# A change to a kernel

A Trainium2 kernel in Tile. Each change is traced through the code before it is run; then its result is given, and at the end why.

## The inputs

From the reference program:

~~~python
D_MODEL = 1024
BATCH = 1
SEQ = 256
DEPTH = 2
CHUNK = 64
QBLOCK = 64
N_EVEN = (DEPTH + 1) // 2
N_ODD = DEPTH // 2
A_HEADS = 8
A_HEAD_DIM = 64
A_WIDTH = A_HEADS * A_HEAD_DIM
IDX_HEADS = 16
IDX_DIM = 64
TOPK_MAX = 256
REL_BUCKETS = 32
REL_MAX_DIST = 128
B_GROUPS = 8
B_GROUP_DIM = 64
B_WIDTH = B_GROUPS * B_GROUP_DIM
B_CHUNK = 128
C_HEADS = 8
C_KEY_DIM = 128
C_VAL_DIM = 128
C_WIDTH = C_HEADS * C_VAL_DIM
D_FF = 2816
CONV_WIDTH = 3
EPS = 1e-6
AB_SPLITS = (A_WIDTH, A_WIDTH, A_WIDTH, IDX_HEADS * IDX_DIM, IDX_DIM, IDX_HEADS, B_WIDTH, B_WIDTH)
AB_IN = sum(AB_SPLITS)
C_SPLITS = (C_HEADS * C_KEY_DIM, C_HEADS * C_KEY_DIM, C_WIDTH, C_WIDTH)
C_IN = sum(C_SPLITS)
F32 = jnp.float32
DEPTH_2 = 1
DELTA_HEAD_DIM = 128
DELTA_WIDTH = D_MODEL // 2
N_DELTA_HEADS = DELTA_WIDTH // DELTA_HEAD_DIM
SHORT_CONV = 5
POOL_WINDOWS = (2, 4, 8, 16)
N_POOL_GROUPS = len(POOL_WINDOWS)
POOL_WIDTH = D_MODEL - DELTA_WIDTH
POOL_GROUP_DIM = POOL_WIDTH // N_POOL_GROUPS
def setup_inputs(seed=0):
    out = dict(first_inputs(seed))
    for name, value in second_inputs(seed + 1).items():
        if name != "x":
            out[name + "_2"] = value
    return out
def setup_inputs(seed=0):
    import zlib
    import numpy as np
    out = dict(_drawn_inputs(seed))
    spreads = {}
    factors = {'ab_b_s': 4.099,
     'norm_mix_w_2': 3.061,
     'head_norm_w_2': 6.738,
     'pool_scale_2': 3.982,
     'norm_ffn_w_2': 4.169,
     'norm_final_w_2': 2.833}
    for name, (base, spread) in spreads.items():
        noise = np.random.default_rng([zlib.crc32(name.encode()), seed]).standard_normal(out[name].shape)
        drawn = base * np.exp(spread * noise) if base else spread * noise
        out[name] = __import__('jax').numpy.asarray(drawn.astype(out[name].dtype))
    for name, factor in factors.items():
        out[name] = (out[name] * factor).astype(out[name].dtype)
    return out
~~~

## The kernel

This version passes the check below. Parts that the changes do not touch are left out, as marked.

~~~python
from contextlib import ExitStack
import numpy as np
import concourse.bass as bass
import concourse.tile as tile
from concourse import mybir
F32 = mybir.dt.float32
F32R = mybir.dt.float32r
U8 = mybir.dt.uint8
AF = mybir.ActivationFunctionType
OP = mybir.AluOpType
AX = mybir.AxisListType
PSUM = bass.MemoryType.PSUM
DRAM = bass.MemoryType.DRAM
D = 1024
S = 256
# ... lines 16 to 20 left out
NE = 16
CAP = 32
# ... lines 23 to 51 left out
class Kernel:
    def __init__(self, ctx, tc, I, out, dbg=None, stop=99):
        self.tc, self.nc, self.I, self.out, self.dbg, self.stop = tc, tc.nc, I, out, dbg, stop
# ... lines 55 to 57 left out
        self.sm = tp(name="sm", bufs=2)
# ... lines 59 to 67 left out
    def acc(self):
        return self.psA.tile([128, 512], F32, name="acc")
    def mm(self):
        return self.psM.tile([128, 512], F32, name="mm")
# ... lines 72 to 77 left out
    def row_bc(self, src_row, n, parts=128):
        return bass.AP(tensor=src_row.tensor, offset=src_row.offset, ap=[[0, parts], [1, n]])
    def gains(self, more=1):
        I = self.I
        rows = (I["mix_norm"][0:1, :], I["ffn_norm"][0:1, :], I["mix_norm"][1:2, :], I["ffn_norm"][1:2, :],
                I["final_norm"].rearrange("(a b) -> a b", a=1), I["norm_mix_w_2"], I["norm_ffn_w_2"],
                I["norm_final_w_2"].rearrange("(a b) -> a b", a=1))
        while len(self.gain_rows) < min(self.gain_at + 1 + more, len(rows)):
            g = self.gain.tile([128, D], F32, name="gain")
            self.load(g, self.row_bc(rows[len(self.gain_rows)], D))
            self.gain_rows.append(g)
        self.gain_at += 1
        return self.gain_rows[self.gain_at - 1]
# ... lines 91 to 93 left out
        I, u = self.I, []
# ... lines 95 to 144 left out
    def prepare(self):
        b, k0, k1, c0, c1 = self.units[self.pos + len(self.ready)]
# ... lines 147 to 175 left out
        self.nc.vector.tensor_tensor(l, src, h.bitcast(F32), op=OP.subtract)
# ... lines 177 to 181 left out
    def formB(self, ps, x):
        wh, wl = self.take(8, 128)
        xh, xl = x
        mm = self.nc.tensor.matmul
# ... lines 186 to 197 left out
    def formA(self, ps, x, k0, first, last, final=False):
# ... lines 199 to 221 left out
    def transposes(self, parts, ident=None, bank=None):
        p = self.tp() if bank is None else bank
        for i, a in enumerate(parts):
            n, m = a.shape[0], a.shape[1]
            self.nc.tensor.transpose(p[:m, i * 128:i * 128 + n], a, (ident or self.ident)[:n, :n])
        return p
# ... lines 228 to 241 left out
    def squares(self, t, c, hs, junk, gain=None):
        nc, gp, sm = self.nc, self.nc.gpsimd, self.sm
        two = gain is not None
        m = [sm.tile([128, 1], F32, name=f"m{t}{i}", bufs=2) for i in range(1 + two)]
        if two:
            hg = self.half(t, c)
# ... lines 248 to 277 left out
    def normT(self, g, i=0, between=()):
        xn = [self.spl.tile([128, D], F32, name="xn", bufs=2) for _ in range(2)]
# ... lines 280 to 309 left out
        for n, (c, k0) in enumerate(segs):
# ... lines 311 to 341 left out
        nc, I, per = self.nc, self.I, self.per
# ... lines 343 to 352 left out
    def params(self, pool):
        nc, I, per = self.nc, self.I, self.per
# ... lines 355 to 371 left out
        self.rw = per.tile([128, 8, NE], F32, name="rw")
# ... lines 373 to 394 left out
        nc, I = self.nc, self.I
# ... lines 396 to 405 left out
    def lower_bounds(self):
        nc, sm, lb = self.nc, self.sm, self.lb
# ... lines 408 to 416 left out
        self.ca = ca = sm.tile([128, 2, 8], F32, name="ca", bufs=1)
        nc.vector.tensor_scalar(ca[:, 0], lb[:, 0], -0.5, 0.5, op0=OP.mult, op1=OP.add)
        nc.vector.tensor_tensor(ca[:, 1], lb[:, 0], ca[:, 0], op=OP.add)
    def mixer_ab(self):
        nc, I, sm = self.nc, self.I, self.sm
        with ExitStack() as st:
            sp = st.enter_context(self.tc.tile_pool(name="s1", bufs=1))
            wk = st.enter_context(self.tc.tile_pool(name="s1w", bufs=2))
            b8 = lambda: sp.tile([128, 8, S], F32, name="b8", bufs=4)
            g0 = self.gains(0)
            self.preload(5)
            relb = sm.tile([32, 8], F32, name="relb", bufs=1)
# ... lines 429 to 436 left out
            for t in range(2):
                for c in range(2):
                    self.squares(t, c, self.half(t, c), self.acc())
# ... lines 440 to 446 left out
            p = self.mm()
            self.formB(p[:, :S], x)
            bt = self.mm()
# ... lines 450 to 452 left out
            nc.scalar.copy(bs, bt[:8, :384])
# ... lines 454 to 459 left out
            nc.scalar.copy(kiw, p[:80, :S])
            tiw = sp.tile([128, 2, 16], F32, name="tiw")
            tik = sp.tile([128, 2, 64], F32, name="tik")
            ssk = sm.tile([128, 2], F32, name="ssk", bufs=1)
            dup = sp.tile([128, 2, 2, 64], F32, name="dup")
            ikT = sp.tile([128, S], F32, name="ikT")
            bias = b8()
            bsT = sm.tile([128, 8], F32, name="bsT", bufs=1)
            def index_keys():
# ... lines 469 to 472 left out
                for t in range(2):
                    nc.scalar.activation(dup[:, t, 0, :], tik[:, t, :], AF.Square, accum_out=ssk[:, t:t + 1])
# ... lines 475 to 479 left out
            def index_keys_turned():
                p = self.transposes([dup[:, t].rearrange("p d c -> p (d c)") for t in range(2)])
                nc.scalar.copy(ikT, p[:, :S])
            def bias_part(i):
                p = self.tp()
                nc.tensor.matmul(p, self.flip, brev[:, 2 * i:2 * i + 2, :], start=True, stop=True)
                nc.scalar.copy(bias[:, 2 * i:2 * i + 2, :], p.rearrange("p (a c) -> p a c", a=2))
            def spatial(i):
                if i < 2:
                    p = self.transposes([ws[:, 4 * i + j, :] for j in range(4)])
                    nc.scalar.copy(wsT[:, 4 * i:4 * i + 4, :], p.rearrange("p (a c) -> p a c", a=4))
# ... lines 491 to 494 left out
            def pairs(dst, scale=1.0):
                hold = []
                def step(m):
                    if m % 2 == 0:
                        hold.append(self.mm())
# ... lines 500 to 512 left out
            def scores(t, h0, per):
                W = 128 * (t + 1)
                pp = [self.tp(), self.tp()]
                for i in range(per):
                    for e in range(2):
                        h = h0 + 2 * i + e
                        r = slice(64 * e, 64 * e + 64)
                        nc.tensor.matmul(pp[e][:, i * W:(i + 1) * W], iqT[r, h // 2, t * 128:(t + 1) * 128], ikT[r, :W],
                                         start=True, stop=True)
                for e in range(2):
                    rl = wk.tile([128, 512], F32, name="rl")
# ... lines 524 to 533 left out
            def select(t, rounds):
                W = 128 * (t + 1)
                for i in rounds:
                    m8 = sm.tile([128, 8], F32, name="m8")
                    nc.vector.max(m8, score[t])
                    nc.vector.match_replace(score[t], m8, score[t], GONE)
                if rounds[-1] == 7:
                    nc.vector.tensor_scalar(score[t], score[t], GONE, NEG, op0=OP.not_equal, op1=OP.mult)
                    nc.gpsimd.tensor_tensor(bp[t], bias[:, :, S - W:], score[t][:, None, :].to_broadcast([128, 8, W]),
# ... lines 543 to 547 left out
            pr, pT, mx, den = {}, {}, {}, {}
            def logits(t, h0, per):
                W = 128 * (t + 1)
                if h0 == 0:
                    pr[t], mx[t] = b8(), sm.tile([128, 8], F32, name="mx")
                pp = [self.tp(), self.tp()]
                for i in range(per):
                    for e in range(2):
                        h = h0 + 2 * i + e
                        r = slice(64 * e, 64 * e + 64)
                        nc.tensor.matmul(pp[e][:, i * W:(i + 1) * W], qT[r, h // 2, t * 128:(t + 1) * 128],
                                         kT[r, h // 2, :W], start=True, stop=True)
                for e in range(2):
                    for i in range(per):
                        h = h0 + 2 * i + e
                        nc.vector.tensor_tensor_reduce(out=pr[t][:, h, :W], in0=pp[e][:, i * W:(i + 1) * W],
                                                       in1=bp[t][:, h, :], op0=OP.add, op1=OP.max, scale=1.0,
                                                       scalar=GONE, accum_out=mx[t][:, h:h + 1])
                if h0 + 2 * per == 8:
                    nc.vector.tensor_scalar(mx[t], mx[t], -1.0, None, op0=OP.mult)
                    den[t] = sm.tile([128, 8], F32, name="den")
            def expo(t, hs):
                W = 128 * (t + 1)
                for h in hs:
                    nc.scalar.activation(pr[t][:, h, :W], pr[t][:, h, :W], AF.Exp, bias=mx[t][:, h:h + 1],
                                         accum_out=den[t][:, h:h + 1])
            def share(t, q):
                W = 128 * (t + 1)
                a = slice(4 * q, 4 * q + 4)
                nc.vector.reciprocal(den[t][:, a], den[t][:, a])
                for h in range(4 * q, 4 * q + 4):
                    d = den[t][:, h:h + 1]
                    nc.vector.tensor_scalar(pr[t][:, h, :W], pr[t][:, h, :W], d, None, op0=OP.mult)
            def turn(t, q):
                if q == 0:
                    pT[t] = b8()
                for kt in range(t + 1):
                    p = self.transposes([pr[t][:, 4 * q + j, kt * 128:(kt + 1) * 128] for j in range(4)])
                    nc.scalar.copy(pT[t].rearrange("p h (k c) -> p k h c", k=2)[:, kt, 4 * q:4 * q + 4, :],
                                   p.rearrange("p (a c) -> p a c", a=4))
            def values(t):
                o = self.tp()
                for h in range(8):
                    r = slice(64 * (h % 2), 64 * (h % 2) + 64)
# ... lines 592 to 594 left out
                cs = slice(t * 128, (t + 1) * 128)
                self.split_x(ya[0][:, :, cs], ya[1][:, :, cs], o.rearrange("p (a c) -> p a c", a=4))
            def v_done(ps):
                for t in range(2):
                    nc.scalar.copy(vt[:, t, :], ps[t])
            gv = self.spl.tile([128, D], F32, name="xn", bufs=2).rearrange("p (t c) -> p t c", t=2)
            gu = self.spl.tile([128, D], F32, name="xn", bufs=2).rearrange("p (t c) -> p t c", t=2)
            def gv_done(ps):
                rr = []
                for t in range(2):
                    nc.scalar.activation(gv[:, t, :], ps[t], AF.Gelu_apprx_tanh)
                    ss = sm.tile([128, 1], F32, name="ss")
                    sqj = wk.tile([128, 512], F32, name="rl")
                    nc.scalar.activation(sqj, gv[:, t, :], AF.Square, accum_out=ss)
                    rr.append(self.rstd(ss, 1.0 / 512, 1))
# ... lines 610 to 615 left out
            def mix(q):
                p = self.mm()
# ... lines 618 to 621 left out
                mixed.append(p)
            def gate():
                both = sp.tile([128, 2, 4, 2 * 128], F32R, name="yb")
                yb.extend([both[:, 0], both[:, 1]])
                for t in range(2):
                    p = self.transposes([gu[:, t, j * 128:(j + 1) * 128] for j in range(4)])
                    cs = slice(t * 128, (t + 1) * 128)
# ... lines 629 to 637 left out
            held = []
            main = pairs(qT, 0.125) + pairs(kT) + self.formA_steps(x, v_done)
            main += self.formA_steps(x, held.append) + self.formA_steps(x, held.append)
            self.along(main, {
                0: ((scores, 1, 0, 2),), 1: ((scores, 1, 4, 2),), 2: ((scores, 1, 8, 2),), 3: ((scores, 1, 12, 2), (low, nc.gpsimd)),
                4: ((select, 1, (0, 1, 2, 3)),), 5: ((select, 1, (4, 5, 6, 7)), (scores, 0, 0, 4)), 6: ((scores, 0, 8, 4),),
                7: ((select, 0, (0, 1, 2, 3)),), 8: ((logits, 1, 0, 2), (select, 0, (4, 5))),
                9: ((logits, 1, 4, 2), (select, 0, (6, 7)), (low, nc.vector)), 10: ((expo, 1, range(4)), (logits, 0, 0, 4)),
# ... lines 646 to 648 left out
            gv_done(held[0])
            gu_done(held[1])
# ... lines 651 to 656 left out
    def ffn(self, l):
        nc, I, sm = self.nc, self.I, self.sm
        wu, wd = I["ffn_w_up"][l], I["ffn_w_down"][l]
        with ExitStack() as st:
            wk = st.enter_context(self.tc.tile_pool(name=f"fw{l}", bufs=3))
            g = self.gains()
            cw = self.cw[l]
            ps = [[self.acc() for _ in range(2)] for _ in range(2)]
# ... lines 665 to 669 left out
            def conv(p, yi, ch):
                nc.scalar.activation(yi, p, AF.Identity, scale=cw[:, 2, ch:ch + 1], bias=cw[:, 3, ch:ch + 1])
# ... lines 672 to 675 left out
            def low(yy):
                gh = wk.tile([128, S], F32R, name="gh")
                gl = wk.tile([128, S], F32R, name="gl")
                self.split_x(gh, gl, yy[:, 0, :])
                return gh, gl
            def down(j, gg):
                wh, wl = [a[:, 0, :].rearrange("p (c n) -> p c n", c=2) for a in self.take(1, D, j == NJ - 1)]
# ... lines 683 to 691 left out
            for j in range(NJ + 1):
                if j < NJ:
                    pa, pb = self.mm(), self.tp()
# ... lines 695 to 697 left out
                if j < NJ:
                    yy = wk.tile([128, 2, S], F32, name="yy")
# ... lines 700 to 710 left out
            gain = self.gains() if l else None
            for t in range(2):
                for c in range(2):
                    self.squares(t, c, ps[c][t], self.mm(), gain)
            self.sums = ps
        self.dump(f"h{2 + 2 * l}", self.h.rearrange("p a b -> p (a b)"))
    def mixer_c(self):
        nc, I, sm = self.nc, self.I, self.sm
        with ExitStack() as st:
            sp = st.enter_context(self.tc.tile_pool(name="s3", bufs=1))
            wk = st.enter_context(self.tc.tile_pool(name="s3w", bufs=2))
            g = self.gains()
            gco, rst = self.gco, self.crow[:, 64:64 + S]
            at = sp.tile([128, 8, 2, 128], F32, name="at")
# ... lines 725 to 727 left out
            for t in range(2):
                for c in range(2):
                    nc.scalar.copy(self.half(t, c), self.sums[c][t])
# ... lines 731 to 734 left out
            iv = sp.tile([128, 2, D], F32, name="iv")
            gt = sp.tile([128, 2, D], F32, name="gt")
            two = lambda p: p.rearrange("p (a c) -> p a c", a=2)
            def f_done(m, p):
                nc.scalar.activation(kk[:, m - 1:m + 1, :], two(p), AF.Tanh, scale=0.5)
                for mm in (m - 1, m):
                    nc.vector.tensor_scalar(kk[:, mm, :], kk[:, mm, :], ca[:, 0, mm:mm + 1], ca[:, 1, mm:mm + 1],
                                            op0=OP.mult, op1=OP.add)
            def q_done(m, p):
                th = wk.tile([128, 512], F32, name="X", bufs=6)
                nc.scalar.activation(th, p, AF.Tanh, scale=0.5)
                nc.vector.scalar_tensor_tensor(qq[:, m - 1:m + 1, :], two(th), 1.0, two(p), op0=OP.add, op1=OP.mult)
            def pairs(done):
                hold = []
                def step(m):
                    if m % 2 == 0:
                        hold.append(self.mm())
# ... lines 752 to 756 left out
            def i_done(c):
                def f(ps):
                    for t in range(2):
                        nc.scalar.copy(iv[:, t, c * 512:(c + 1) * 512], ps[t])
                return f
            def gate_done(c):
                def f(ps):
                    for t in range(2):
                        gts = gt[:, t, c * 512:(c + 1) * 512]
                        nc.scalar.activation(gts, ps[t], AF.Tanh, scale=0.5)
                        nc.vector.scalar_tensor_tensor(gts, gts, 1.0, ps[t], op0=OP.add, op1=OP.mult)
# ... lines 768 to 770 left out
            def heads(hp):
                hs = slice(2 * hp, 2 * hp + 2)
# ... lines 773 to 776 left out
            def level(hp, li):
# ... lines 778 to 781 left out
                x2 = wk.tile([128, 512], F32, name="X", bufs=6)
                Xv, bv = cut(two(x2)), cut(b2)
                def differences():
                    ref = bv[:, :, hf - 1:hf].to_broadcast([128, 512 // B, hf])
                    nc.vector.tensor_tensor(Xv[:, :, :hf], ref, bv[:, :, :hf], op=OP.subtract)
                    nc.gpsimd.tensor_tensor(Xv[:, :, hf:], bv[:, :, hf:], ref, op=OP.subtract)
                def decay():
                    nc.scalar.activation(x2, x2, AF.Exp)
# ... lines 790 to 793 left out
            def products(hp, a, b, mask):
                p = self.tp()
                for i in range(2):
                    for t in range(2):
                        ts = slice(t * 128, (t + 1) * 128)
                        nc.tensor.matmul(four(p)[:, 2 * i + t, :], a[:, i, ts], b[:, i, ts], start=True, stop=True)
                nc.vector.copy_predicated(at[:, 2 * hp:2 * hp + 2].rearrange("p h t c -> p (h t) c"),
                                          self.levels[:, mask:mask + 1, :].to_broadcast([128, 4, 128]), four(p))
            def chunk_ends(hp):
                b2, k2, q2 = heads(hp)
                KE = two(wk.tile([128, 512], F32, name="X", bufs=6))
                QE = two(wk.tile([128, 512], F32, name="X", bufs=6))
                eb = sm.tile([128, 8, 1], F32, name="eb")
# ... lines 807 to 809 left out
                def differences():
                    nc.vector.tensor_tensor(c64(KE), last.to_broadcast([128, 8, 64]), c64(b2), op=OP.subtract)
                def decay():
                    nc.scalar.activation(KE, KE, AF.Exp)
                    nc.scalar.activation(QE, b2, AF.Exp)
                    nc.scalar.activation(eb, last, AF.Exp)
# ... lines 816 to 827 left out
            def tiles(hp):
# ... lines 829 to 832 left out
                nc.scalar.copy(ax[:, 2 * hp:2 * hp + 2, :], two(p[:, :256]))
            y = self.chunks(sp, "yT", 8)
            O = {}
            def outputs(hp):
                p = self.tp()
                for t in range(2):
                    for i in range(2):
                        h = 2 * hp + i
                        hc = slice(h * 128, (h + 1) * 128)
# ... lines 842 to 847 left out
                sso = sm.tile([128, 4], F32, name="sso4")
                ov = self.spl.tile([128, D], F32, name="xn", bufs=2)[:, :512]
                for j in range(4):
                    nc.scalar.activation(four(ov)[:, j, :], four(p)[:, j, :], AF.Square, accum_out=sso[:, j:j + 1])
# ... lines 852 to 894 left out
    def norm_norm(self):
        g2 = self.gains()
        self.rate_h = [self.r[0, t] for t in range(2)]
        return self.normT(g2, 1)
    def mixer_d(self):
        nc, I, sm = self.nc, self.I, self.sm
        with ExitStack() as st:
            sp = st.enter_context(self.tc.tile_pool(name="s5", bufs=1))
            wk = st.enter_context(self.tc.tile_pool(name="s5w", bufs=2))
            dp = self.x_stack.enter_context(self.tc.tile_pool(name="s5d", bufs=1, side="right"))
# ... lines 905 to 920 left out
            def qkv(first, dst):
                def silu(m):
                    d2 = dst[0][:, m:m + 2, :]
                    th = wk.tile([128, 2, S], F32, name="W1", bufs=3)
                    nc.scalar.activation(th, d2, AF.Tanh, scale=0.5)
                    nc.vector.scalar_tensor_tensor(d2, th, 1.0, d2, op0=OP.add, op1=OP.mult)
                def step(m):
                    if m == 0:
                        dst.append(sp.tile([128, 4, S], F32, name="kT") if first == 4 else dp.tile([128, 4, S], F32, name="vT"))
                    if m < 4:
                        p = self.mm()
# ... lines 932 to 939 left out
            def to_tokens(src, dst, t):
                p = self.transposes([src[:, h, t * 128:(t + 1) * 128] for h in range(4)])
                nc.scalar.copy(dst[:, t], four(p))
            c8 = lambda n: sm.tile([128, 2, 2, 4], F32, name=n, bufs=1)
# ... lines 944 to 949 left out
            def rates(i):
                if i == 0:
                    p = self.mm()
                    self.formB(p[:, :S], x)
                    nc.scalar.copy(abT, p[:16, :S])
                elif i == 1:
# ... lines 956 to 958 left out
                    nc.vector.tensor_tensor(xa, ab[:, :, :, 0, :], dtb[:, None, :, :].to_broadcast([128, 2, 2, 4]), op=OP.add)
                    nc.vector.tensor_scalar(ax, xa, -1.0, None, op0=OP.mult)
                    nc.vector.tensor_tensor(ax, ax, xa, op=OP.max)
                    nc.scalar.activation(nea, nea, AF.Exp)
                    nc.scalar.activation(bet, ab[:, :, :, 1, :], AF.Tanh, scale=0.5)
                elif i == 2:
                    nc.scalar.activation(ee, ax, AF.Exp, scale=-1.0)
# ... lines 966 to 971 left out
                    nc.gpsimd.tensor_tensor(ax, ee, ax, op=OP.subtract)
                    nc.gpsimd.tensor_scalar(xa, xa, 0.0, None, op0=OP.max)
                elif i == 3:
                    nc.scalar.activation(ln, uu, AF.Ln)
                    nc.vector.reciprocal(uu, uu)
# ... lines 977 to 979 left out
                    nc.gpsimd.tensor_tensor(gg, ln, nea[:, None, :, :].to_broadcast([128, 2, 2, 4]), op=OP.mult)
                else:
# ... lines 982 to 985 left out
                    nc.scalar.activation(eg, G, AF.Exp)
# ... lines 987 to 990 left out
            ssk = sm.tile([128, 8], F32, name="ssk8", bufs=1)
            def keys(i):
                if i < 2:
                    to_tokens(kT[0], kt, i)
                    sq = wk.tile([128, 4, 128], F32, name="ov")
                    nc.scalar.activation(sq, kt[:, i], AF.Square)
                    nc.vector.tensor_reduce(ssk[:, 4 * i:4 * i + 4], sq, axis=AX.X, op=OP.add)
                elif i == 2:
                    rk = self.rstd(ssk, 0.25, 8)
                    nc.gpsimd.tensor_scalar(rk, rk, 0.5, None, op0=OP.mult)
                    for t, e in ((0, nc.vector), (1, nc.gpsimd)):
                        e.tensor_tensor(kt[:, t], kt[:, t], rk[:, 4 * t:4 * t + 4, None].to_broadcast([128, 4, 128]), op=OP.mult)
                else:
                    t = i - 3
                    p = self.transposes([kt[:, t, h, :] for h in range(4)])
                    nc.scalar.copy(kT[0][:, :, t * 128:(t + 1) * 128], four(p))
            eye4 = self.ident[:, None, :].to_broadcast([128, 4, 128])
            lvl = lambda i: self.levels[:, i:i + 1, :].to_broadcast([128, 4, 128])
            m4 = lambda a: a[:, None, :].to_broadcast([128, 4, 128])
# ... lines 1010 to 1015 left out
            def decays(n):
                d, t = g = groups[n]
                p = self.transposes([G[:, d, t, h:h + 1].to_broadcast([128, 128]) for h in range(4)])
                Cn[g], DT[g] = t4(dp, f"Cn{n}"), t4(sp, f"DT{n}")
                nc.vector.tensor_tensor(DT[g], four(p), G[:, d, t, :, None].to_broadcast([128, 4, 128]), op=OP.subtract)
                nc.gpsimd.tensor_tensor(Cn[g], DT[g], m4(self.mask_cs[d]), op=OP.add)
                if d == t:
                    e = 127 if d == 0 else 0
                    nc.vector.tensor_tensor(kdc[:, d, :], four(p)[:, :, e], G[:, d, t, :], op=OP.subtract)
                    nc.scalar.activation(kdc[:, d, :], kdc[:, d, :], AF.Exp)
                else:
                    qdec[d] = t4(sp, f"qdec{d}")
                    nc.scalar.activation(qdec[d], four(p), AF.Exp)
            def exps(n):
                nc.scalar.activation(Cn[groups[n]], Cn[groups[n]], AF.Exp, scale=-1.0)
            def late_decays(n):
                d, t = g = groups[n]
                nc.gpsimd.tensor_tensor(DT[g], DT[g], m4(self.mask_sc[d]), op=OP.add)
                nc.scalar.activation(DT[g], DT[g], AF.Exp)
            def products(t):
                PK[t] = self.acc()
# ... lines 1037 to 1046 left out
            def turned(n):
                g = groups[n]
                p = self.transposes([T[g][:, h, :] for h in range(4)])
                nc.scalar.copy(U[g], four(p))
            W1 = {}
            def product(a, b):
                p = self.acc()
# ... lines 1054 to 1057 left out
            def level(n):
                li, g = 1 + n // 4, groups[n % 4]
                d, t = g
                def first():
                    W1[g] = wk.tile([128, 4, 128], F32, name="W1", bufs=3)
                    nc.scalar.copy(W1[g], four(product(Cn[g], U[g])))
# ... lines 1064 to 1066 left out
                def third():
                    if li < 6:
                        p = self.transposes([U[g][:, h, :] for h in range(4)])
                        nc.scalar.copy(T[g], four(p))
# ... lines 1071 to 1073 left out
                    nc.vector.tensor_tensor(vb[g], vt[:, t], hbet[:, t, d, :, None].to_broadcast([128, 4, 128]), op=OP.mult)
                    by = kdc[:, d, :, None] if d == t else eg[:, d, t, :, None]
                    nc.gpsimd.tensor_tensor(kd[g], kt[:, t], by.to_broadcast([128, 4, 128]), op=OP.mult)
                return first, second, third
            sc = sm.tile([128, 8], F32, name="sc8", bufs=1)
            def queries(i):
                if i == 0:
                    qs = self.spl.tile([128, D], F32, name="xn", bufs=2).rearrange("p (a b) -> p a b", a=4)
                    nc.gpsimd.tensor_tensor(qs, qT[0], qT[0], op=OP.mult)
                    qT.append(qs)
                elif i > 1:
# ... lines 1085 to 1087 left out
                    p = self.acc()
# ... lines 1089 to 1093 left out
                else:
# ... lines 1095 to 1099 left out
                    sq = sm.tile([128, 8], F32, name="sq8", bufs=1)
# ... lines 1101 to 1105 left out
            def pool_load(gi):
                p = self.mm()
                self.formB(p[:, :S], x)
                buf = self.spl.tile([128, D], F32, name="xn", bufs=2)
                nc.gpsimd.memset(buf[:, 0:16], 0.0)
                nc.gpsimd.memset(buf[:, 272:280], 0.0)
                nc.scalar.copy(buf[:, 16:272], p[:, :S])
                pool[gi] = buf
            def pool_sum(gi):
                buf = pool[gi]
                cur, first, step, i = buf[:, :280], 0, 1, 1
                while step < 2 << gi:
# ... lines 1118 to 1122 left out
            def pool_mean(gi):
                up, cur = pool[gi]
                pm = t4(wk, "De").rearrange("p h c -> p (h c)")[:, :S]
                nc.vector.scalar_tensor_tensor(pm, cur[:, :S], 1.0 / (2 << gi), up, op0=OP.mult, op1=OP.subtract)
                for e, c0 in enumerate((0, S - 8)):
                    pe = pm[:, c0:c0 + 8]
                    nc.gpsimd.tensor_tensor(pe, cur[:, c0:c0 + 8], inv[:, gi, e, :], op=OP.mult)
                    nc.gpsimd.tensor_tensor(pe, pe, up[:, c0:c0 + 8], op=OP.subtract)
                pool[gi] = pm
            def pool_out(gi):
                pp = self.acc()[:, :S]
# ... lines 1134 to 1136 left out
            def pool_low(gi):
                nc.vector.scalar_tensor_tensor(yP[1][:, gi, :], pool[gi], psc[:, gi:gi + 1], yP[0][:, gi, :].bitcast(F32),
                                               op0=OP.mult, op1=OP.subtract)
# ... lines 1140 to 1144 left out
            def start(d):
                g, o = (d, d), (d, 1 - d)
                p = into(self.tp(), U[g], vb[g])
                vn[g] = t4(wk, "De")
                nc.scalar.copy(vn[g], p)
                p = into(self.mm(), kd[o], U[o])
                wT[d] = wk.tile([128, 4, 128], F32, name="W1", bufs=3)
                nc.vector.tensor_scalar(wT[d], p, -1.0, None, op0=OP.mult)
            def state(d):
                p = into(self.tp() if d else self.mm(), kd[d, d], vn[d, d])
                st1[d] = t4(wk, "st1")
                (nc.scalar.copy if d else nc.vector.tensor_copy)(st1[d], p)
            def fresh(d):
                o = (d, 1 - d)
                p = self.tp() if d else self.mm()
                for h in range(4):
                    hc = slice(h * 128, (h + 1) * 128)
                    nc.tensor.matmul(p[:, hc], U[o][:, h, :], vb[o][:, h, :], start=True, stop=False)
                    nc.tensor.matmul(p[:, hc], wT[d][:, h, :], st1[d][:, h, :], start=False, stop=True)
                vn[o] = wk.tile([128, 4, 128], F32, name="W1", bufs=3)
                nc.scalar.copy(vn[o], four(p))
            def outputs(t):
                p = self.mm()
                d = 1 - t
                for h in range(4):
                    hc = slice(h * 128, (h + 1) * 128)
# ... lines 1171 to 1173 left out
                sso = sm.tile([128, 4], F32, name="sso4")
                ov[t] = wk.tile([128, 512], F32, name="ov")
                for h in range(4):
                    nc.scalar.activation(four(ov[t])[:, h, :], four(p)[:, h, :], AF.Square, scale=sc[:, 4 * t + h:4 * t + h + 1],
                                         accum_out=sso[:, h:h + 1])
# ... lines 1179 to 1186 left out
            def outputs_turned(t):
                if t == 0:
                    y.extend(self.spl.tile([128, D], F32R, name="xn", bufs=2).rearrange("p (k c) -> p k c", k=4) for _ in range(2))
                p = self.transposes([ov[t][:, h * 128:(h + 1) * 128] for h in range(4)])
                cs = slice(t * 128, (t + 1) * 128)
                self.split_x(y[0][:, :, cs], y[1][:, :, cs], four(p))
            gz = []
            def z_done(ps):
                gz.append(sp.tile([128, 2, 512], F32, name="kT"))
# ... lines 1196 to 1217 left out
            dense = [lambda: [to_tokens(vT[0], vt, t) for t in range(2)]]
            for n in range(5):
                dense.append(qs[n])
                if n < 4:
                    dense.append(call(late_decays, n))
            self.weave(lv[:24], dense + [call(queries, i) for i in (2, 3, 0, 1)])
            for f in lv[24:]:
                f()
            out = self.out_steps({0: y, 4: yP}, ((0, 4), (1, 4), (0, 0), (1, 0)))
            def experts():
                self.x_stack.close()
                for b, *_ in self.units:
                    if "v" not in b:
                        self.fetch(b)
                raw2 = self.ctx.enter_context(self.tc.tile_pool(name="raw2", bufs=self.RAW2, side="right"))
                self.expert_plan()
                self.slots += [self.rawp] * 2 + [raw2] * self.RAW2
                self.expert_ahead(len(self.slots))
            self.along(self.formA_steps(x, z_done) + out, {
                0: ((start, 0),), 1: ((start, 1),), 2: ((state, 0), (state, 1)), 3: ((fresh, 0), (fresh, 1), (experts,)),
                4: ((outputs, 0),), 5: ((outputs, 1),), 6: ((outputs_turned, 0),), 7: ((outputs_turned, 1),)})
        self.rate_h = None
        self.dump("h6", self.h.rearrange("p a b -> p (a b)"))
    def expert_plan(self):
        wg, wu, wd = [self.I[f"expert_w_{n}_2"][0] for n in ("gate", "up", "down")]
        src = []
        for e in range(NE):
            for w in (wg, wu):
                src += [w[e, k * 128:(k + 1) * 128, :] for k in range(8)]
            v = wd[e].rearrange("(cb j p) c -> j p cb c", cb=4, j=4)
            if e < NE - 1:
                src += [v[j, :, 2 * i:2 * i + 2, :] for j in range(4) for i in range(2)]
            else:
                src += [v[j, :, :, c * 512:(c + 1) * 512] for c in range(2) for j in range(4)]
        self.src, self.slots, self.blocks, self.used = src, [], [], 0
    def expert_ahead(self, n):
        while len(self.blocks) < min(n, len(self.src)):
            src = self.src[len(self.blocks)]
            v = self.slots[len(self.blocks) % len(self.slots)].tile([128, 2048], F32, name="w")
            if len(src.shape) == 3:
                v = v.rearrange("p (a c) -> p a c", a=src.shape[1])
            self.load(v, src)
            self.blocks.append(v)
    def expert_block(self, use):
        use(self.blocks[self.used])
        self.used += 1
        self.expert_ahead(self.used + len(self.slots))
    def moe(self):
        nc, I, sm = self.nc, self.I, self.sm
        slots, ahead, block = self.slots, self.expert_ahead, self.expert_block
        with ExitStack() as st:
# ... lines 1269 to 1300 stand in the diff
            nc.vector.tensor_copy(wkt, p[:NE, :S])
            for _ in range(CAP // 8):
                m8 = sm.tile([NE, 8], F32, name="m8e")
                nc.vector.max(m8, wkt)
                nc.vector.match_replace(wkt, m8, wkt, GONE)
            nc.vector.tensor_scalar(wkt, wkt, GONE, None, op0=OP.is_equal)
# ... lines 1307 to 1335 stand in the diff
                pg = []
                hg = wk.tile([128, 512], F32, name="hg", bufs=1)
                for i in range(2):
                    p = self.mm()
                    def project(v, k):
                        for cb in range(4):
# ... lines 1342 to 1358 stand in the diff
                        nc.vector.tensor_tensor(hg, hg, p, op=OP.mult)
                p = self.transposes([hg[:, j * 128:(j + 1) * 128] for j in range(4)])
                hT = wk.tile([128, 4, 128], F32, name="hT", bufs=1)
                nc.scalar.copy(hT, p.rearrange("p (j c) -> p j c", j=4))
                py = [self.mm(), self.tp()]
                def down(v, j, i, c):
                    h = hT[:, j, i * 32:(i + 1) * 32]
                    nc.tensor.matmul(py[c][32 * i:32 * i + 32, :], h, v, start=j == 0, stop=j == 3)
                def back(c):
# ... lines 1368 to 1374 stand in the diff
                            block(lambda v: [down(v[:, u, c * 512:(c + 1) * 512], j, 2 * i + u, c)
                                             for c in range(2) for u in range(2)])
                    for c in range(2):
                        back(c)
                else:
                    for c in range(2):
                        for j in range(4):
                            block(lambda v: [down(v[:, i, :], j, i, c) for i in range(4)])
                        back(c)
                        for t in range(2):
                            self.add_h(t, c, acc[t][c])
            for e in range(NE):
# ... lines 1387 to 1392 stand in the diff
    RAW2, RAW3 = 6, 6
    def run(self):
        self.ctx.enter_context(self.tc.manual_schedule())
        self.ahead = 3
        self.low = self.nc.vector
        self.plan()
        self.setup()
        with ExitStack() as st:
            self.spl = st.enter_context(self.tc.tile_pool(name="spl", bufs=4))
            self.x_stack = st.enter_context(ExitStack())
            self.xtp = self.x_stack.enter_context(self.tc.tile_pool(name="xtp", bufs=1, side="right"))
            self.mixer_ab()
            if self.stop <= 1:
                return
            self.late = st.enter_context(self.tc.tile_pool(name="late", bufs=1))
            self.ffn(0)
            if self.stop <= 2:
                return
            self.mixer_c()
            if self.stop <= 3:
                return
            self.ffn(1)
            if self.stop <= 4:
                return
            self.mixer_d()
            if self.stop <= 5:
                return
        self.moe()
_NAMES = (
    "x", "rel_bias", "hgrn_lb", "mix_norm", "ffn_norm", "final_norm", "ab_w_in", "ab_idx_k_norm", "ab_gmlp_norm",
    "ab_w_s", "ab_b_s", "ab_w_out", "c_w_in", "c_out_norm", "c_w_out", "ffn_w_up", "ffn_conv_w", "ffn_conv_b",
    "ffn_w_down", "norm_mix_w_2", "w_in_2", "conv_w_2", "a_log_fwd_2", "dt_bias_fwd_2", "a_log_bwd_2",
# ... lines 1425 to 1427 left out
def kernel(**inputs):
# ... lines 1429 to 1437 left out
    out = nc.dram_tensor("out_0_dram", (1, S, D), F32, kind="ExternalOutput").ap()
# ... lines 1439 to 1443 left out
~~~

## The check

Each version is built for the chip and then run in the instruction-level simulator with its race detector on. The run must end, and the outputs must be finite and agree with the reference within bounds. A version can fail by a data race, a semaphore race, a deadlock, NaN or inf, wrong values, a read of memory that it has not written, or a refusal by the build. The simulator fills memory that was never written with NaN and refuses most reads of bytes that still belong to an earlier tile. Tile gives a tile its slot at its first write; tiles of one tag take their slots in the order in which the code first writes them, while other ready work may be reordered; a deadlock over slots is found when the kernel is built. The race detector takes semaphore waits and drains, with what follows from them, as order. Queue order serves between TensorE's matmuls and transposes, except in the row-tile case below; on another engine it does not order a compute instruction's write after an earlier compute instruction's read, whatever the distance. It also counts as data races, when nothing orders them, two engines on one PSUM bank and 32-partition quadrant, reads included; two matmuls from different row tiles of one tiling mode into one bank and quadrant; and two Pool instructions in which different Q7 cores both read or both write the same 16 partitions, the cores being counted from each operand's start partition. A wait on an engine's compute instruction covers its earlier compute instructions. Most reads of SBUF or PSUM bytes last written under another tensor's name are refused, padding included.

## Change 1, to the kernel above

~~~diff
--- before.py
+++ after.py
@@ -1269,32 +1269,38 @@
             sp = st.enter_context(self.tc.tile_pool(name="s6", bufs=1))
             wk = st.enter_context(self.tc.tile_pool(name="s6w", bufs=2))
             pr = sp.tile([128, 2, NE], F32, name="pr")
-            oh = sp.tile([128, 2, NE, CAP], F32R, name="oh")
-            parts = sp.tile([128, 2, 2, D], F32R, name="sct")
+            oh = sp.tile([128, 2, NE, CAP], F32, name="oh")
+            xgT = sp.tile([128, 8, 512], F32, name="xgT")
             raw3 = st.enter_context(self.tc.tile_pool(name="raw3", bufs=self.RAW3))
             slots += [self.rawp] * 3 + [raw3] * self.RAW3
             g = self.gains()
-            gfin = self.gains()
+            xnT = raw3.tile([128, 2048], F32, name="w").rearrange("p (k c) -> p k c", k=8)
+            xn = raw3.tile([128, 2048], F32, name="w").rearrange("p (t c) -> p t c", t=2)
             ahead(len(slots))
             rw, iot = self.rw, self.crow[:, None, 64 + S:]
-            room = sp.tile([128, 2, 2048], F32, name="xgT")
-            xnT, xn = room[:, 0].rearrange("p (k c) -> p k c", k=8), room[:, 1].rearrange("p (t c) -> p t c", t=2)
+            logits = [self.mm(), self.mm()]
+            def router(t, k0):
+                for k in range(k0, k0 + 4):
+                    nc.tensor.matmul(logits[t][:, :NE], xnT[:, k, t * 128:(t + 1) * 128], rw[:, k, :], start=k == 0,
+                                     stop=k == 7)
+            def softmax(t):
+                p = logits[t][:, :NE]
+                nmx = sm.tile([128, 1], F32, name="nmx1")
+                nc.vector.tensor_reduce(nmx, p, axis=AX.X, op=OP.max, negate=True)
+                den = sm.tile([128, 1], F32, name="den1")
+                nc.scalar.activation(pr[:, t, :], p, AF.Exp, bias=nmx, accum_out=den)
+                nc.vector.reciprocal(den, den)
+                nc.vector.tensor_scalar(pr[:, t, :], pr[:, t, :], den, None, op0=OP.mult)
             for t, q in self.norm(g, [xn[:, t, :] for t in range(2)]):
+                if t and q:
+                    router(0, 0)
                 p = self.transposes([xn[:, t, (4 * q + j) * 128:(4 * q + j + 1) * 128] for j in range(4)])
                 nc.scalar.copy(xnT[:, 4 * q:4 * q + 4, t * 128:(t + 1) * 128], p.rearrange("p (j c) -> p j c", j=4))
-            for t in range(2):
-                p = self.mm()
-                for k in range(8):
-                    nc.tensor.matmul(p[:, :NE], xnT[:, k, t * 128:(t + 1) * 128], rw[:, k, :], start=k == 0, stop=k == 7)
-                nmx = sm.tile([128, 1], F32, name="nmx1")
-                nc.vector.tensor_reduce(nmx, p[:, :NE], axis=AX.X, op=OP.max, negate=True)
-                den = sm.tile([128, 1], F32, name="den1")
-                nc.scalar.activation(pr[:, t, :], p[:, :NE], AF.Exp, bias=nmx, accum_out=den)
-                nc.vector.reciprocal(den, den)
-                nc.vector.tensor_scalar(pr[:, t, :], pr[:, t, :], den, None, op0=OP.mult)
-            for t in range(2):
-                nc.scalar.copy(parts[:, 0, t, :], xn[:, t, :])
-                nc.gpsimd.tensor_tensor(parts[:, 1, t, :], xn[:, t, :], parts[:, 0, t, :].bitcast(F32), op=OP.subtract)
+            router(0, 4)
+            router(1, 0)
+            softmax(0)
+            router(1, 4)
+            softmax(1)
             p = self.transposes([pr[:, 0, :], pr[:, 1, :]])
             both = wk.tile([128, 2, S], F32, name="yv")
             wkt, cnt = both[:NE, 0], both[:NE, 1]
@@ -1307,29 +1313,40 @@
             nc.vector.tensor_tensor_scan(cnt, wkt, wkt, 0.0, OP.add, OP.max)
             nc.vector.tensor_tensor(cnt, cnt, wkt, op=OP.mult)
             p = self.transposes([cnt[:, :128], cnt[:, 128:]])
-            slot = wk.tile([128, 512], F32, name="hg", bufs=1)[:, :2 * NE].rearrange("p (t e) -> p t e", t=2)
+            slot = sm.tile([128, 2, NE], F32, name="slot", bufs=1)
             nc.vector.tensor_copy(slot, p.rearrange("p (t c) -> p t c", t=4)[:, :2, :NE])
-            for t in range(2):
-                nc.vector.tensor_tensor(oh[:, t], iot.to_broadcast([128, NE, CAP]),
-                                        slot[:, t, :, None].to_broadcast([128, NE, CAP]), op=OP.is_equal)
-            xgT = sp.tile([128, 8, 512], F32, name="xgT")
-            def gather(k):
+            def chosen(e0, e1):
+                for t in range(2):
+                    n = e1 - e0
+                    nc.vector.tensor_tensor(oh[:, t, e0:e1], iot.to_broadcast([128, n, CAP]),
+                                            slot[:, t, e0:e1, None].to_broadcast([128, n, CAP]), op=OP.is_equal)
+            def gather(k, e0, e1, p):
+                for t in range(2):
+                    nc.tensor.matmul(p, xn[:, t, k * 128:(k + 1) * 128], oh[:, t, e0:e1].rearrange("p e c -> p (e c)"),
+                                     start=t == 0, stop=t == 1)
+            def gather_first(k0):
                 p = self.acc()
-                kc = slice(k * 128, (k + 1) * 128)
+                for i in range(4):
+                    gather(k0 + i, 0, 4, p[:, i * 128:(i + 1) * 128])
+                for c, f in ((0, nc.vector.tensor_copy), (2, nc.scalar.copy)):
+                    f(xgT[:, k0 + c:k0 + c + 2, :128], p.rearrange("p (k c) -> p k c", k=4)[:, c:c + 2, :])
+            def gather_rest(k):
+                p = self.acc()
+                gather(k, 4, NE, p[:, :384])
+                (nc.scalar.copy if k % 2 else nc.vector.tensor_copy)(xgT[:, k, 128:], p[:, :384])
+            chosen(0, 4)
+            gather_first(0)
+            chosen(4, NE)
+            gather_first(4)
+            def scatter_rows(e):
+                rp = wk.tile([128, 2, 4, CAP], F32, name="rp")
                 for t in range(2):
-                    o = oh[:, t].rearrange("p e c -> p (e c)")
-                    nc.tensor.matmul(p, parts[:, 0, t, kc], o, start=t == 0, stop=False)
-                    nc.tensor.matmul(p, parts[:, 1, t, kc], o, start=False, stop=t == 1)
-                (nc.scalar.copy if k % 2 else nc.vector.tensor_copy)(xgT[:, k, :], p)
-            sct = []
-            def scatter_rows(t, e0):
-                rp = wk.tile([128, 4, 4, CAP], F32, name="yv")
-                src = oh[:, t, e0:e0 + 4, :].bitcast(F32)
-                for e in range(4):
-                    nc.vector.tensor_scalar(rp[:, e], src[:, e:e + 1, :].to_broadcast([128, 4, CAP]),
-                                            pr[:, t, e0 + e:e0 + e + 1], None, op0=OP.mult)
-                p = self.transposes([rp[:, e].rearrange("p r c -> p (r c)") for e in range(4)])
-                nc.scalar.copy(sct[0][:, t, e0:e0 + 4, :], p.rearrange("p (e c) -> p e c", e=4))
+                    nc.vector.tensor_scalar(rp[:, t], oh[:, t, e:e + 1, :].to_broadcast([128, 4, CAP]), pr[:, t, e:e + 1],
+                                            None, op0=OP.mult)
+                p = self.transposes([rp[:, t].rearrange("p r c -> p (r c)") for t in range(2)])
+                sct = wk.tile([128, 2, 128], F32, name="sct")
+                nc.scalar.copy(sct, p[:, :S].rearrange("p (t c) -> p t c", t=2))
+                return sct
             acc = []
             def expert(e):
                 x = lambda k: xgT[:, k, e * CAP:(e + 1) * CAP]
@@ -1342,17 +1359,13 @@
                             nc.tensor.matmul(p[32 * cb:32 * cb + 32, :], x(k), v[:, cb * 512:(cb + 1) * 512], start=k == 0,
                                              stop=k == 7)
                     for k in range(8):
+                        block(lambda v: project(v, k))
                         if e == 0 and i == 0:
-                            for u in ((0, 1) if k == 0 else (k + 1,)):
-                                if u < 8:
-                                    gather(u)
-                        block(lambda v: project(v, k))
-                    if e == 0 and i == 0:
-                        sct.append(sp.tile([128, 2, NE, 128], F32, name="sct"))
-                        acc.extend([self.acc(), self.acc()] for _ in range(2))
-                        for e0 in range(0, NE, 4):
-                            for t in range(2):
-                                scatter_rows(t, e0)
+                            gather_rest(k)
+                    if i == 0:
+                        sct = scatter_rows(e)
+                        if e == 0:
+                            acc.extend([self.acc(), self.acc()] for _ in range(2))
                     if i == 0:
                         nc.scalar.activation(hg, p, AF.Silu)
                     else:
@@ -1368,7 +1381,7 @@
                     yv = wk.tile([128, 512], F32, name="yv")
                     (nc.scalar.copy if c else nc.vector.tensor_copy)(yv, py[c])
                     for t in range(2):
-                        nc.tensor.matmul(acc[t][c], sct[0][:, t, e, :], yv, start=e == 0, stop=e == NE - 1)
+                        nc.tensor.matmul(acc[t][c], sct[:, t, :], yv, start=e == 0, stop=e == NE - 1)
                 if e < NE - 1:
                     for j in range(4):
                         for i in range(2):
@@ -1387,6 +1400,7 @@
                 expert(e)
             self.dump("h7", self.h.rearrange("p a b -> p (a b)"))
             fin = [xgT[:, 2 * t:2 * t + 2, :].rearrange("p a b -> p (a b)") for t in range(2)]
+            gfin = self.gains()
             for t, q in self.norm(gfin, fin):
                 if q == 1:
                     self.load(self.out[0, t * 128:(t + 1) * 128, :], fin[t])
~~~

### Trace

1. The diff in order.
 - Hunk 1a: `oh` becomes F32, `parts` goes, and `xgT` moves up into `sp`. `room` goes. `xnT` and `xn` become two `raw3` tiles of name "w" and shape [128, 2048]. `gfin = self.gains()` leaves this place.
 - Hunk 1b: the router matmuls are cut into `router(t, k0)` over two `mm` banks, with a `softmax(t)` function. The F32R split of `xn` is removed.
 - Hunk 2a: `slot` moves from `wk` "hg" to `sm`. `chosen` replaces the loop that wrote `oh`, and `gather(k, e0, e1, p)` with `gather_first` and `gather_rest` replaces the old `gather(k)`.
 - Hunk 2b: `scatter_rows(e)` makes a per-expert `sct` from `wk` "rp" and "sct".
 - Hunk 3: the order in `expert`: `block` first, then `gather_rest(k)` for expert 0.
 - Hunk 4: `back` reads the new `sct`. Hunk 5: `gfin` is fetched at the end.

2. The "w" tag of `raw3`. The pool is opened with `bufs=self.RAW3`, and the class has `RAW2, RAW3 = 6, 6`, so the tag has six slots. Its users are now `xnT`, `xn`, and every weight block whose `slots` entry is `raw3`. The tile names agree: `raw3.tile([128, 2048], F32, name="w")` in the new lines, and `.tile([128, 2048], F32, name="w")` in `expert_ahead`. The default tag is the name, so all share the six slots.

3. Which blocks fall into `raw3`. In `experts`, `self.slots += [self.rawp] * 2 + [raw2] * self.RAW2` gives 8 entries, and `expert_ahead(8)` loads blocks 0 to 7. In `moe`, `slots` is the same list, and `slots += [self.rawp] * 3 + [raw3] * self.RAW3` extends it in place to 17. Then `ahead(len(slots))` loops from `len(self.blocks)` = 8 to 16. Index 8 % 17 = 8 is `rawp`, as are 9 and 10; indices 11, 12, 13, 14, 15, 16 are `raw3`. That is six weight tiles, exactly the pool's size.

4. Question: who gets the six slots first, `xnT`/`xn` or blocks 11 to 16? The `tile()` calls of `xnT` and `xn` stand before `ahead(len(slots))`, but a slot is given at the first write. `ahead` writes each block at `self.load(v, src)`, within that call. The first write of `xn` comes later, in `for t, q in self.norm(g, [xn[:, t, :] for t in range(2)])`. The first write of `xnT` comes later still, in `nc.scalar.copy(xnT[:, 4 * q:4 * q + 4, ...`. No printed line between the two `tile()` calls and `ahead` writes either one. So the order of first writes is block 11, 12, 13, 14, 15, 16, `xn`, `xnT`; tiles of one tag keep that order. The body of `load` is left out; it is the call that fills the block from DRAM.

5. Question: can one of the blocks 11 to 16 be released before `xn` is written? In `src`, expert 0 has 16 gate and up blocks (0 to 7 gate, 8 to 15 up) and then the down blocks from 16. Block 11 is the up block k = 3, block 15 the up block k = 7, block 16 the first down block. Each is read only through `expert_block`, in the order 0, 1, 2, and so on. Block 11's reader is `nc.tensor.matmul(p[32 * cb:32 * cb + 32, :], x(k), v[...]`, with `x(k)` = `xgT[:, k, e * CAP:(e + 1) * CAP]`.

6. What that reader needs: `xgT[:, k, :128]` is written in `gather_first`, from a matmul with `xn[:, t, k * 128:(k + 1) * 128]` as its stationary operand. It also needs `oh`, which comes from `slot`, `cnt`, `pr`, and so from `logits`, computed from `xnT`. Both therefore require `xn` to hold data. Block 16's reader needs `hT`, from `hg`, from the same `xgT`. The ring is: `xn` waits for block 11's release; block 11's release waits for its matmul; that matmul waits for `xgT`; `xgT` waits for `xn`. Reordering of other ready work cannot help, as every one of the six holders sits behind `xn`.

7. Could another pool give relief? Blocks 8 to 10 sit in `rawp` and 0 to 7 in `rawp`/`raw2`; their release does nothing for `raw3`. In the version before, `xnT` and `xn` lay in `room` of `sp`, outside this ring, so the six blocks could wait harmlessly for expert 0. The removal of `room` is what closes the ring.

8. The remaining places. `router(0, 0)` runs at t = 1, q = 1 and reads `xnT[:, 0:4, :128]`, written at t = 0, q = 0. `router(0, 4)` reads k = 4 to 7 of t = 0, written at t = 0, q = 1. The two logits groups lie in two `mm` tiles, so the `start` of `router(1, 0)` clears nothing of `logits[0]`. The Trainium skill's PSUM page limits that clearing to the bank and quadrants written, which settles interleaving here.

9. `gather_first` puts four groups of 128 columns one after another in one bank, each opened and finished (t = 0, then 1) before the next. A later `start` clears bits only, not the finished data, so the sums stand. `gather_rest` writes 384 columns, 1536 bytes, within a 2 KiB bank. Both operands are F32, `xn` and `oh`.

10. Expert 0 needs columns 0 to 31, covered by `gather_first(0)` and `gather_first(4)`. Columns 128 on belong to experts 4 and later, and `gather_rest` has gone through all eight k within expert 0. `acc.extend` comes after the last `gather_rest(7)`. `sct` is set at i = 0, ahead of `back`, in every expert. `rp` is fully written over both t before the two transposes.

11. `gfin` at the end: `gains` hands out the eighth row, its load waits on nothing that the changed part holds. The bufs of the gain pool are in a left-out line; nothing rests on it.

12. Weighing: one fault is found, the slot ring on `raw3` "w", certain in every schedule since first writes of a tag keep code order. The arithmetic of the rest shows no error in the printed lines. The ring is met while the kernel is built, before any value is computed. Forecast: the build finds that `xn` can never get a slot, a deadlock.

Verdict before the run: it deadlocks (chance of passing: 4 in 100).

### Result

The version deadlocked.

~~~text
DeadlockException: Deadlock detected!
Tile w_9054 (needed by I-9075, InstTensorScalarPtr from kernel.py::275) is waiting for a slot of tag 'w' (without tag= or offset=, a tile's tag is its name) of pool 'raw3' (bufs=6); all of that tag's slots are held by w_9061, w_9063, w_9065, w_9067, w_9069, w_9071.
Tile w_9188 (needed by I-9189, InstDMACopy from kernel.py::75) is waiting for a slot of tag 'w' (without tag= or offset=, a tile's tag is its name) of pool 'raw' (bufs=5); all of that tag's slots are held by w_8805, w_8807, w_9055, w_9057, w_9059.
If the tiles on a line above must be live at the same time, raise bufs= for their tag or give some of them another tag.
  line 1453, in kernel: with tile.TileContext(nc) as tc:
~~~

## Trying a fix

Steps 4 to 6 found it: `w_9054` is `xn`, and `w_9061` to `w_9071` are blocks 11 to 16, holding all six `raw3` slots. `w_9188` is block 17, stalled behind unread block 0. The early load must leave two slots for `xn` and `xnT`.

~~~diff
--- before.py
+++ after.py
@@ -1277,5 +1277,5 @@
             xnT = raw3.tile([128, 2048], F32, name="w").rearrange("p (k c) -> p k c", k=8)
             xn = raw3.tile([128, 2048], F32, name="w").rearrange("p (t c) -> p t c", t=2)
-            ahead(len(slots))
+            ahead(len(slots) - 2)
             rw, iot = self.rw, self.crow[:, None, 64 + S:]
             logits = [self.mm(), self.mm()]
~~~

Blocks 11 to 14, `xn` and `xnT` fill six slots. The first `expert_block` then asks for 18 blocks: 15 and 16 take the slots freed by the router and by `gather_rest(7)`, which stands before either block is read. Space is unchanged. The loads likely sit on a queue that no compute waits behind, since block 17's was reached. Left-out uses of PSUM tiles in `norm` are the main remaining risk. Chance of passing: 88 in 100.

The patched version passed the check.

The run confirms that two `raw3` slots kept free of early loads end the deadlock, and the check reported no second fault behind it; the patched version was not run on a chip. The patch removes the ring itself. Its price is that two blocks are asked for later than in the kernel before the change: block 15 is first asked for after block 0 is used, though `xnT` is done at `router(1, 4)`, and block 16 waits for `gather_rest(7)`. The guess about the load queue stays unproven.

## Why change 1 failed

The deciding rule, stated with the check, is that a tile takes its slot at its first write, and that first writes within one tag keep the order of the code. A `tile()` call placed before the prefetch therefore reserves nothing. In the kernel before the change, `room` in `sp` kept both working tiles out of the tag, so the six prefetched blocks could wait for expert 0 without harm.

On a chip. The build stops while the instructions are being ordered, so no program exists and nothing reaches a chip.

The trace in hindsight. Steps 3 to 6 decided it, and they hold. The trace did not foresee the message's second line, on `raw`, which is a follow-on.

Step 4 leaned on the left-out body of `load`; step 8 on the left-out order in which `norm` yields (t, q). The result settles the slot order, while the PSUM and gather checks of steps 8 to 10 could not be run in the failing version. The patched version keeps those lines and passed.

To carry over. When working tiles are moved into a pool that prefetched blocks already fill, count the prefetch's first writes against `bufs` before the working tiles' first write, not at their `tile()` calls. Then check whether any holder can be released without the waiting tile.
